# A change to a kernel

A Trainium2 kernel in raw Bass. Each change is traced through the code before it is run; then its result is given, and at the end why.

## The inputs

From the reference program:

~~~python
D_MODEL = 1024
BATCH = 1
SEQ = 512
DEPTH = 1
DEC_BATCH = 8
DEC_SEQ = 8
PAST_LEN = 4096
PAGE_SIZE = 128
D_MIX = D_MODEL
DN_HEADS = 4
DN_DK = 128
DN_DV = 128
DN_QK = DN_HEADS * DN_DK
DN_V = DN_HEADS * DN_DV
DN_CONV = 4
DN_CHUNK = 64
QKV_DIM = 2 * DN_QK + DN_V
SG_GROUPS = 4
SG_CH = (D_MIX - DN_V) // SG_GROUPS
SG_WIDTH = SG_GROUPS * SG_CH
SG_CHUNK = 128
P_IN = QKV_DIM + DN_V + 2 * DN_HEADS + 2 * SG_WIDTH
MEM_LEN = 256
MEM_HEADS = 4
MEM_HD = D_MODEL // MEM_HEADS
PEER_HEADS = 8
PEER_NKEYS = 128
PEER_NEXP = PEER_NKEYS * PEER_NKEYS
PEER_DKEY = 128
PEER_TOPK = 16
PEER_BLOCK = 128
EPS = 1e-6
kernel_name = 'hymba_deltanet_sgu_peer_step'
F32 = jnp.float32
~~~

The reference program's inputs, by name, type and shape:

~~~text
x_prompt: float32 [1, 512, 1024]
x_sample: float32 [8, 8, 1024]
state_delta: float32 [1, 8, 4, 128, 128]
state_conv: float32 [1, 8, 3, 1536]
cache_mem_k: float32 [1, 8, 256, 4, 256]
cache_mem_v: float32 [1, 8, 256, 4, 256]
mem_prompt: float32 [1, 256, 1024]
w_in: float32 [1, 1024, 3080]
conv_w: float32 [1, 4, 1536]
a_log: float32 [1, 4]
dt_bias: float32 [1, 4]
o_norm_g: float32 [1, 128]
sg_ln_g: float32 [1, 4, 128]
sg_ln_b: float32 [1, 4, 128]
sg_w: float32 [1, 4, 128, 128]
sg_b: float32 [1, 4, 128]
w_out: float32 [1, 1024, 1024]
norm_mix_g: float32 [1, 1024]
norm_mem_g: float32 [1, 1024]
mem_norm_g: float32 [1, 1024]
w_mq: float32 [1, 1024, 1024]
w_mk: float32 [1, 1024, 1024]
w_mv: float32 [1, 1024, 1024]
w_mo: float32 [1, 1024, 1024]
norm_ffn_g: float32 [1, 1024]
peer_wq: float32 [1, 1024, 1024]
peer_keys: float32 [1, 8, 2, 128, 64]
peer_u: float32 [1, 16384, 1024]
peer_v: float32 [1, 16384, 1024]
final_norm_g: float32 [1024]
~~~

## The kernel

This version passes the check below. Parts that the changes do not touch are left out, as marked.

~~~python
from contextlib import ExitStack
import numpy as np
import concourse.bass as bass
from concourse import mybir
F32 = mybir.dt.float32
F32R = mybir.dt.float32r
BF16 = mybir.dt.bfloat16
U32 = mybir.dt.uint32
ALU = mybir.AluOpType
ACT = mybir.ActivationFunctionType
AX = mybir.AxisListType.X
P = 128
D = 1024
KT = D // P
# ... lines 15 to 25 left out
NKEY = 128
PH = 8
TOPK = 16
# ... lines 29 to 42 left out
def constant_table():
    t = np.zeros((P, C_N), np.float32)
    s = np.arange(P)[:, None]
    c = np.arange(P)[None, :]
# ... lines 47 to 58 left out
    t[:, C_ROWB:C_ROWB + NB] = s // DS == np.arange(NB)[None, :]
    t[:, C_COLB:C_COLB + NB * NS] = (np.arange(NS)[None, :] // DS == np.arange(NB)[:, None]).reshape(1, -1)
# ... lines 61 to 72 left out
        self.eng, self.sem, self.n = eng, sem, 0
# ... lines 74 to 87 left out
def norm_root(act, cst, ps, n, rstd, sums, roots, bank=0):
    act.wait_ge(sums, 1)
    act.activation(rstd[:, 0:n].rearrange("p (a n) -> p a n", a=2), ps[:, bank:bank + 2, 0:n // 2], ACT.Sqrt,
                   bias=cst[:, C_EPS:C_EPS + 1], scale=1.0 / D).then_inc(roots, 1)
# ... lines 92 to 108 left out
class SplitTiles:
    def __init__(self, nc, ctx, sem, name, first=None):
        sb = lambda n, s, dt=F32: ctx.enter_context(nc.sbuf_tensor(name + n, s, dt))
# ... lines 112 to 115 left out
        else:
            self.hi, self.lo = ([nc.alloc_sbuf_tensor_at(name + n, [P, KT, P], F32R, offset=first + i * 4 * D)[:, :, :]]
                                for i, n in enumerate(("w_hi0", "w_lo0")))
        self.loaded = [sem(f"{name}w_loaded{i}") for i in range(3)]
        self.high, self.low, self.used = sem(name + "w_high"), sem(name + "w_low"), sem(name + "w_used")
# ... lines 121 to 123 left out
    def load(self, sp, m, src):
        if m >= 3:
            sp.wait_ge(self.low, m - 2)
        sp.dma_start(self.raw[:, m % 3], src).then_inc(self.loaded[m % 3], 16)
    def split_high(self, act, m):
        act.wait_ge(self.loaded[m % 3], 16 * (m // 3 + 1))
        if m >= 2:
            act.wait_ge(self.used, m - 1)
        act.copy(self.hi[m % 2], self.raw[:, m % 3]).then_inc(self.high, 1)
    def split_low(self, pool, m):
        pool.wait_ge(self.high, m + 1)
        if m >= 2:
            pool.wait_ge(self.used, m - 1)
        pool.tensor_tensor(self.lo[m % 2], self.raw[:, m % 3], self.hi[m % 2].bitcast(F32), ALU.subtract
                           ).then_inc(self.low, 1)
    def products(self, pe, m, ps, slot, xhi, xlo, chunks=WHOLE, parts=None):
        pe.wait_ge(self.low, m + 1)
# ... lines 141 to 148 left out
def split_input_high(act, x, xhi, ready, high):
    for k in range(KT):
        act.wait_ge(ready, k + 1)
        act.copy(xhi[:, k, :], x[:, k, 0:xhi.shape[2]]).then_inc(high, 1)
def split_input_low(dve, x, xhi, xlo, high, low, k):
    dve.wait_ge(high, k + 1)
    dve.tensor_tensor(xlo[:, k, :], x[:, k, 0:xhi.shape[2]], xhi[:, k, :].bitcast(F32), ALU.subtract
                      ).then_inc(low, 1)
def mixer_inputs(nc, io, sem, hT, cst, gains, rows, ps, cT, zT, vv, gate):
    with ExitStack() as ctx:
        def sb(name, shape, dt=F32):
            return ctx.enter_context(nc.sbuf_tensor("in_" + name, shape, dt))
# ... lines 161 to 173 left out
        h_loaded, loaded = [sem(f"in_h_loaded{i}") for i in range(2)], sem("in_loaded")
        cst_loaded, gains_loaded = sem("in_cst_loaded"), sem("in_gains_loaded")
        squares, sums, roots, normed = sem("in_squares"), sem("in_sums"), sem("in_roots"), sem("in_normed")
        high, low = sem("in_high"), sem("in_low")
# ... lines 178 to 199 left out
        def _(sp):
# ... lines 201 to 208 left out
            sp.dma_start(wab[:, :, :], w_in[:, :, 2048:2056]).then_inc(loaded, 16)
            sp.dma_start(cw[:, :, :], io["conv_w"]).then_inc(loaded, 16)
            sp.dma_start(stc[:, :, :, :], io["state_conv"]).then_inc(loaded, 16)
            sp.dma_start(rows[:, :], io["rows"].partition_broadcast(P)).then_inc(loaded, 16)
# ... lines 213 to 225 left out
        def _(pe):
            pe.wait_ge(cst_loaded, 16)
            norm_sums(pe, cst, nT, ps, NT, squares, sums)
            for i, (kind, x) in enumerate(ITEMS):
# ... lines 230 to 232 left out
                if kind == "ab":
                    pe.wait_ge(loaded, 64)
# ... lines 235 to 239 left out
                elif kind == "tile":
                    tiles.products(pe, x, ps, slot, nhi, nlo, parts=low if x == 0 else None)
# ... lines 242 to 254 left out
        def _(act):
# ... lines 256 to 264 left out
            split_input_high(act, nT, nhi, normed, high)
            act.wait_ge(zeroed, 1)
            act.wait_ge(loaded, 64)
# ... lines 268 to 273 left out
            for i, (kind, x) in enumerate(ITEMS):
# ... lines 275 to 282 left out
                if kind == "ab":
                    act.copy(gate[:, 0:4, :], ps[:, s, 0:32].rearrange("p (i c) -> p i c", c=8))
                    act.copy(gate[0:NS, 4, :], ps[0:NS, s, 32:40]).then_inc(taken, 1)
# ... lines 286 to 290 left out
                elif kind == "turn":
                    for a, (t0, n) in enumerate(TILES[2 * x:2 * x + 2]):
                        ins = act.copy(vv[0:n, 2 * x + a, :], ps[0:n, s + a, :])
                    ins.then_inc(taken, 1)
                elif x < QKV_TILES:
                    act.wait_ge(edges, x + 1)
                    act.copy(pre[:, x % 2, 3:3 + HALF], ps[:, s, 0:HALF])
                    act.copy(pre[:, x % 2, 3 + HALF:3 + SEQ], ps[:, s + 1, 0:SEQ - HALF])
                    act.copy(pre[:, x % 2, 3 + SEQ:].rearrange("p (b t) -> p b t", t=3 + DS)[:, :, 3:],
# ... lines 300 to 320 left out
        def _(dve):
# ... lines 322 to 328 left out
            norm_scale(dve, chain, gains, G_MIX, hT, NT, rstd[:, 0], nT, roots, normed,
                       lambda k: split_input_low(dve, nT, nhi, nlo, high, low, k))
            dve.wait_ge(loaded, 64)
# ... lines 332 to 361 left out
            for m in range(8):
# ... lines 363 to 370 left out
                elif m == 4:
                    chain.after(dve.tensor_tensor(v3, v3, last(st[:, 0, :].unsqueeze(2), P), ALU.subtract))
# ... lines 373 to 391 left out
def mixer_core(nc, io, sem, cst, gains, rows, ps, cT, zT, vv, gate, tiles, stored):
    NTILE = len(TILES)
    with ExitStack() as ctx:
        def sb(name, shape, dt=F32):
            return ctx.enter_context(nc.sbuf_tensor("dl_" + name, shape, dt))
# ... lines 397 to 422 left out
        S = sb("S", [P, 2, H, P])
        loaded, wS_zero, wS_loaded, states = (sem("dl_loaded"), sem("dl_wS_zero"), sem("dl_wS_loaded"),
# ... lines 425 to 456 left out
        def _(sp):
            sp.dma_start(wT[:, :, :], io["sg_wT"].rearrange("g s t -> s g t")).then_inc(loaded, 16)
# ... lines 459 to 698 left out
        def _(act):
            def exps_1(i):
# ... lines 701 to 704 left out
                act.copy(cols[0:n, i, :], ps[0:n, 2, 0:8])
# ... lines 706 to 719 left out
            for j, (l, i) in enumerate(STEPS):
# ... lines 721 to 726 left out
                act.copy(X[0:n, j % 2, :, 0:n], ps[0:n, j % 2, 0:H * n].rearrange("p (h n) -> p h n", h=H)
                         ).then_inc(x_out, 1)
            def take_values(i):
# ... lines 730 to 732 left out
                act.copy(vn[:, i % 2, :, :], ps[:, 1, 0:512].rearrange("p (h v) -> p h v", h=H)).then_inc(vn_ready, 1)
            def take_output(i):
                act.wait_ge(o_mm, i + 1)
                act.copy(cT[:, 8:12, i * P:i * P + P], ps[:, 2, 0:H * P].rearrange("p (h n) -> p h n", h=H)
# ... lines 737 to 761 left out
            act.copy(vns, ps[0:NS, 4, 0:512].rearrange("p (h v) -> p h v", h=H)).then_inc(vns_ready, 1)
# ... lines 763 to 769 left out
            act.copy(cT[:, 8:12, SEQ:NT], ps[:, 5, 0:H * NS].rearrange("p (h n) -> p h n", h=H)).then_inc(os_out, 1)
# ... lines 771 to 778 left out
        def _(dve):
            chain = Chain(dve, dve_seq)
            hn = lambda bank, n, p=P: ps[0:p, bank, 0:H * n].rearrange("p (h n) -> p h n", h=H)
            def decays(i):
                n = TILES[i][1]
                dve.wait_ge(act_a, i + 1)
                for h in range(H):
                    dve.tensor_scalar(dec[i % 2][0:n, h, 0:n], ps[0:n, 7 * (i % 2), h * n:h * n + n],
                                      cols[0:n, i, h:h + 1], 0.0, ALU.subtract, ALU.min)
                dve.tensor_tensor(ecols[0:n, i, 1, :], cols[0:n, i, 4:8], cols[0:n, i, 0:4], ALU.subtract
# ... lines 789 to 821 left out
            dve.wait_ge(loaded, 16)
# ... lines 823 to 826 left out
            for j, (l, i) in enumerate(STEPS):
                n = TILES[i][1]
                if l == 0:
                    dve.wait_ge(x_mm, j + 1)
                    one = over(ident[0:n, 0:n], 1, H)
                    dve.tensor_tensor(Dm[i][0:n, :, 0:n], one, hn(j % 2, n, n), ALU.subtract)
                    dve.tensor_tensor(Em[0:n, i, :, 0:n], one, Mb[0:n, j % 3, :, 0:n], ALU.subtract
# ... lines 834 to 837 left out
                if not final(j):
                    dve.tensor_tensor(Dm[i][0:n, :, 0:n], Dm[i][0:n, :, 0:n], hn(2 + j % 2, n, n), ALU.subtract)
                dve.tensor_tensor(Em[0:n, i, :, 0:n], Em[0:n, i, :, 0:n], hn(4 + j % 2, n, n),
                                  ALU.subtract).then_inc(de_done, 1)
# ... lines 842 to 856 left out
            def remainder(i):
# ... lines 858 to 863 left out
                dve.tensor_tensor(R[:, :, :], bv[:, i], t3, ALU.subtract).then_inc(r_ready, 1)
# ... lines 865 to 880 left out
            def sample_remainder():
# ... lines 882 to 885 left out
                dve.tensor_tensor(Rs, bv[0:NS, 4], t3, ALU.subtract).then_inc(rs_ready, 1)
# ... lines 887 to 929 left out
def mixer_output(nc, io, sem, hT, ps, cT, tiles, stored):
    with ExitStack() as ctx:
# ... lines 932 to 934 left out
        high, low, added = sem("ou_high"), sem("ou_low"), sem("ou_added")
# ... lines 936 to 947 left out
        def _(act):
            for k in range(KT):
                act.copy(ohi[:, k, :], cT[:, 8 + k, :]).then_inc(high, 1)
# ... lines 951 to 955 left out
        def _(pe):
            for m in range(KT):
                if m >= 4:
                    pe.wait_ge(added, m - 3)
                tiles.products(pe, m, ps, m % 4, ohi, olo, parts=None if m else low)
        @block.vector
        def _(dve):
            for k in range(KT):
                dve.wait_ge(high, k + 1)
                dve.tensor_tensor(olo[:, k, :], cT[:, 8 + k, :], ohi[:, k, :].bitcast(F32), ALU.subtract
                                  ).then_inc(low, 1)
# ... lines 967 to 969 left out
def memory_attention(nc, io, sem, hT, cst, gains, ps):
# ... lines 971 to 976 left out
    with ExitStack() as ctx:
        def sb(name, shape, dt=F32):
            return ctx.enter_context(nc.sbuf_tensor("at_" + name, shape, dt))
# ... lines 980 to 984 left out
        mv = sb("mv", [P, 2, D])
# ... lines 986 to 1002 left out
        high, low = sem("at_high"), sem("at_low")
# ... lines 1004 to 1052 left out
        def _(pe):
# ... lines 1054 to 1069 left out
            for m in range(MEMORY, QUERY):
# ... lines 1071 to 1076 left out
                tiles.products(pe, m, ps, m % 4, nhi, nlo, parts=low if m == MEMORY else None)
# ... lines 1078 to 1110 left out
            def mix(i):
# ... lines 1112 to 1122 left out
                for b in range(NB):
# ... lines 1124 to 1127 left out
                    for h in range(4):
                        for m in range(2):
                            mm = pe.matmul(ps[0:NS, 4 + h // 2, (h % 2) * 256:(h % 2 + 1) * 256],
                                           qm[:, b % 2, 2 * h + m], vc[:, m * D + h * 256:m * D + (h + 1) * 256],
# ... lines 1132 to 1161 left out
        def _(act):
# ... lines 1163 to 1169 left out
            for m in range(QUERY):
                tiles.split_high(act, m + 2)
                act.wait_ge(tiles.used, m + 1)
                if m < MEMORY:
                    dst = mkT if m < KT else mvT
                    act.copy(dst[:, m % KT], ps[:, m % 4, 0:MEM]).then_inc(taken, 1)
                else:
                    act.copy(in2(qT[:, m - MEMORY]), pair(ps, m, NT)).then_inc(taken, 1)
                if m < KT:
                    act.activation(qT[:, m, :], hT[:, m, :], ACT.Square).then_inc(squares, 1)
                elif m < MEMORY:
                    if m == KT:
                        norm_root(act, cst, ps, NT, rstd, sums, roots, 4)
                    elif KT + 2 <= m < KT + 6:
                        for k in range(2 * (m - KT - 2), 2 * (m - KT - 1)):
                            act.wait_ge(normed, k + 1)
                            act.copy(nhi[:, k, :], qT[:, k, :]).then_inc(high, 1)
            def turn_out(i):
# ... lines 1188 to 1191 left out
                act.copy(probT[:, i % 2, :, 0:n].rearrange("p (a j) n -> p a j n", a=2),
                         ps[:, 2:4, :].rearrange("p a (j n) -> p a j n", j=4)[:, :, :, 0:n]).then_inc(turned_out, 1)
            def mix_high(i):
                t0, n = TILES[i]
                bank = 4 if i < LAST else 6
                if i == LAST:
                    act.wait_ge(cache_used, 2 * NB)
                    act.copy(mixed_s.rearrange("p (a n) -> p a n", a=2), ps[0:NS, 4:6, :]).then_inc(sample_out, 1)
                act.wait_ge(mixed, i + 1)
                act.copy(nhi[:, :, t0:t0 + n].rearrange("p (a j) n -> p a j n", a=2),
# ... lines 1202 to 1225 left out
        def _(dve):
# ... lines 1227 to 1236 left out
            for k in range(KT):
                split_input_low(dve, qT, nhi, nlo, high, low, k)
# ... lines 1239 to 1242 left out
            def mix_low(i):
# ... lines 1244 to 1247 left out
                dve.tensor_tensor(view(nlo), ps[:, bank:bank + 2, :].rearrange("p a (j n) -> p a j n", j=4)[:, :, :, 0:n],
                                  view(nhi).bitcast(F32), ALU.subtract).then_inc(mixed_low, 1)
# ... lines 1250 to 1283 left out
ND = 384
DT = ND // P
G0 = ND
NG = 2 * P
X0 = NT - NG
PICKS = PH * TOPK
SPICKS = PICKS // 2
NPICK = PICKS + SPICKS
LOWEST = -3.0e38
class Gather:
    FIXED = 5
    SLOTS = 7
    def __init__(self, nc, ctx, sem, hT):
        sb = lambda n, s, dt=F32: ctx.enter_context(nc.sbuf_tensor("ga_" + n, s, dt))
        self.ring = sb("ring", [P, self.FIXED, 2 * D])
        h_flat = hT[:, :, :].rearrange("p k n -> p (k n)")
        self.slots = [self.ring[:, i] for i in range(self.FIXED)] + \
                     [h_flat[:, i * 2 * D:(i + 1) * 2 * D] for i in range(self.SLOTS - self.FIXED)]
        self.flat = self.ring[:, :, :].rearrange("p a b -> p (a b)")
        self.x = sb("x", [P, 2, D])
        self.idx = sb("idx", [P, NPICK], U32)
# ... lines 1305 to 1311 left out
    def u(self, n):
        return self.slots[n % self.SLOTS][:, 0:D]
    def v(self, n):
        return self.slots[n % self.SLOTS][:, D:2 * D]
# ... lines 1316 to 1331 left out
    def add(self, dve, n, acc):
# ... lines 1333 to 1335 left out
        if n == PICKS:
# ... lines 1337 to 1344 left out
class Found:
    def __init__(self, nc, ctx, sem):
        place = ctx.enter_context(nc.sbuf_tensor("found", [P, 2, 16 * DT + 24, TOPK], F32))
        self.place = place[:, :, :, :].rearrange("p q r a -> p (q r a)")
        self.best = place[:, 0]
        self.where = place[:, 1].bitcast(U32)
# ... lines 1351 to 1381 left out
def peer_scores(nc, io, sem, hT, cst, gains, ps, xhi, xlo, scores, gather, found, early):
    with ExitStack() as ctx:
        def sb(name, shape, dt=F32):
            return ctx.enter_context(nc.sbuf_tensor("ps_" + name, shape, dt))
# ... lines 1386 to 1389 left out
        qS = gather.x[:, 1, :].rearrange("p (h t) -> p h t", h=PH)
        rstd = gather.x[:, 0, 0:NT]
        tiles = SplitTiles(nc, ctx, sem, "ps_")
        kbd = sb("kbd", [P, PH, 2 * NKEY])
        roots, normed = sem("ps_roots"), sem("ps_normed")
        taken, low, g_high, g_low = sem("ps_taken"), sem("ps_low"), sem("ps_g_high"), sem("ps_g_low")
        keys_zero, keys_loaded = sem("ps_keys_zero"), sem("ps_keys_loaded")
        score_mm, score_out, high, dve_seq = (sem("ps_score_mm"), sem("ps_score_out"), sem("ps_high"),
                                              sem("ps_dve_seq"))
        doubled, q_zero = sem("ps_doubled"), sem("ps_q_zero")
        turned, turned_out, acc_ready, saved = (sem("ps_turned"), sem("ps_turned_out"), sem("ps_acc_ready"),
                                                sem("ps_saved"))
        ident = cst[:, C_ID:C_ID + P]
        block = ctx.enter_context(nc.Block())
        @block.sync
        def _(sp):
            w = io["peer_wq"].rearrange("(k p) c -> p k c", p=P)
            for m in range(KT):
                tiles.load(sp, m, w[:, :, m * P:(m + 1) * P])
                if m == 3:
                    sp.wait_ge(keys_zero, 1)
                    sp.dma_start(kbd[0:64, :, 0:NKEY], io["keysT"][0:64]).then_inc(keys_loaded, 16)
# ... lines 1412 to 1419 stand in the diff
            pool.memset(kbd[:, :, :], 0.0).then_inc(keys_zero, 1)
            pool.memset(qS[:, :, :], 0.0).then_inc(q_zero, 1)
            for m in range(KT):
                tiles.split_low(pool, m)
            pool.wait_ge(early.high, 1)
            pool.tensor_tensor(early.ulo[:, 0], early.u[:, 0], early.uhi[:, 0].bitcast(F32), ALU.subtract
                               ).then_inc(early.low, 1)
        @block.tensor
        def _(pe):
            def products(m):
                if m >= 2:
                    pe.wait_ge(taken, m - 1)
                pe.wait_ge(tiles.low, m + 1)
                for k in range(KT):
                    if m == 0:
                        pe.wait_ge(low, k + 1)
# ... lines 1436 to 1459 left out
            head_scores(PH - 1)
            pe.wait_ge(score_out, PH)
# ... lines 1462 to 1472 left out
        def _(act):
            act.activation(rstd.rearrange("p (a n) -> p a n", a=2), ps[:, 6:8, 0:HALF], ACT.Sqrt,
                           bias=cst[:, C_EPS:C_EPS + 1], scale=1.0 / D).then_inc(roots, 1)
            tiles.split_high(act, 0)
            tiles.split_high(act, 1)
            for k in range(KT):
                act.wait_ge(normed, k + 1)
                act.copy(xhi[:, k, :], nT[:, k, 0:ND]).then_inc(high, 1)
                act.copy(ghi[:, k, :], nT[:, k, X0:NT]).then_inc(g_high, 1)
            def take_scores(h):
                act.wait_ge(score_mm, h + 1)
                ins = act.copy(scores[:, 0:16 * (DT + 1), :].rearrange("p (t r) k -> p t r k", r=16)[:, :, 2 * h:2 * h + 2, :],
                               ps[:, 6:8, :].rearrange("p a (t r k) -> p (a t) r k", t=2, r=2))
                if h >= 4:
                    r = 16 * (DT + 1) + 2 * (h - 4)
                    ins = act.copy(scores[:, r:r + 2, :].rearrange("p r k -> p (r k)"), ps[:, 5, 0:256])
                ins.then_inc(score_out, 1)
            act.wait_ge(q_zero, 1)
            for m in range(KT):
# ... lines 1492 to 1494 left out
                act.copy(qT[:, m, 0:X0], ps[:, 2 * (m % 2), 0:X0])
                s = NS * (m // 4)
                act.copy(qS[:, m, s:s + NS], ps[:, 2 * (m % 2) + 1, NG - NS:NG])
                act.copy(qT[:, m, X0:NT], ps[:, 2 * (m % 2) + 1, 0:NG]).then_inc(taken, 1)
                if m:
                    take_scores(m - 1)
            take_scores(PH - 1)
            act.wait_ge(early.loaded[0], 16)
            act.copy(early.uhi[:, 0], early.u[:, 0]).then_inc(early.high, 1)
            for i in range(2):
                act.wait_ge(turned, i + 1)
                act.copy(gather.x[:, i, :], bank_pair(ps, 4 + 2 * i)).then_inc(turned_out, 1)
        @block.vector
        def _(dve):
            chain = Chain(dve, dve_seq)
            def lows(k):
                dve.wait_ge(high, k + 1)
                dve.tensor_tensor(xlo[:, k, :], nT[:, k, 0:ND], xhi[:, k, :].bitcast(F32), ALU.subtract
                                  ).then_inc(low, 1)
                dve.wait_ge(g_high, k + 1)
                dve.tensor_tensor(glo[:, k, :], nT[:, k, X0:NT], ghi[:, k, :].bitcast(F32), ALU.subtract
# ... lines 1516 to 1526 left out
QUADS = ND // 4
EARLY = 36
LATE = 34
LOOP_PICKS = EARLY + QUADS // PER_STEP + LATE
SLOTS = 72
FIRST_PICK = 13
VECTOR_LOW = FIRST_SPREAD + QUADS // PER_STEP + 2
def pick_step(n):
    if n < EARLY - 2:
        return FIRST_PICK + 11 * n // 9
    if n < EARLY:
        return FIRST_SPREAD - 1
    if n < LOOP_PICKS - LATE:
        return FIRST_SPREAD + n - EARLY
    return FIRST_SPREAD + QUADS // PER_STEP + 9 * (n - LOOP_PICKS + LATE) // 8
class FirstU:
# ... lines 1543 to 1552 stand in the diff
        flat = scores[:, :, :].rearrange("p c k -> p (c k)")
        self.w = flat[:, 0:8 * ND].rearrange("p (s b t) -> p s b t", s=2, b=4)
        self.g = flat[:, 8 * ND:16 * ND].rearrange("p (s k b t) -> p s k b t", s=2, k=ND // 32, b=4)
        self.v = flat[:, 16 * ND:16 * ND + 2 * D].rearrange("p (e d) -> p e d", e=2)
        self.w_loaded = [sem(f"po_w_loaded{i}") for i in range(2)]
        self.g_loaded = [sem(f"po_g_loaded{i}") for i in range(2)]
        self.v_loaded = [sem(f"po_v_loaded{i}") for i in range(2)]
        self.h_stored = [sem(f"ex_h_stored{i}") for i in range(2)]
        self.weighted = sem("po_weighted")
    def load_w(self, sp, io, i):
        for c in range(2):
            sp.wait_ge(self.h_stored[c], 16 * i)
        sp.dma_start(self.w[:, i % 2], io["acts"][i - 1]).then_inc(self.w_loaded[i % 2], 16)
    def load_g(self, sp, io, i):
        q = (i - 1) % (NKEY // 4)
        sp.dma_start(self.g[:, i % 2], io["gates"].rearrange("k p e t -> p k e t")[:, :, 4 * q:4 * q + 4, :]
                     ).then_inc(self.g_loaded[i % 2], 16)
    def weigh(self, dve, s, b0, b1):
        x = self.w[:, s, b0:b1].rearrange("p b (k t) -> p b k t", t=32)
        return dve.tensor_tensor(x, x, self.g[:, s, :, b0:b1].rearrange("p k b t -> p b k t"), ALU.mult)
def peer_experts(nc, io, sem, cst, ps, xhi, xlo, scores, gather, found, output, early):
    NG_QUADS = 8
# ... lines 1575 to 1586 stand in the diff
        digits = cst[:, C_IOTA:C_IOTA + TOPK + 1]
        picks = sb("picks", [P, DT, 3, PICKS])
# ... lines 1589 to 1595 stand in the diff
        l_flat = s_flat[:, 16 * DT * P:16 * (DT + 1) * P]
        cand = l_flat[:, 0:PH * SLOTS].rearrange("p (h c) -> p h c", h=PH)
        quads = [found.place[:, 0:1024], found.place[:, 1024:2048], s_flat[:, 64 * P:72 * P]]
        hot = [x.rearrange("p (i t k) -> p i t k", i=2, t=4) for x in quads]
        u_loaded, high, low = early.loaded, early.high, early.low
        products, gelus = sem("ex_products"), sem("ex_gelus")
        h_stored = output.h_stored
        seq, chosen, dropped, exps, gated = (sem("ex_seq"), sem("ex_chosen"), sem("ex_dropped"), sem("ex_exps"),
                                             sem("ex_gated"))
        turned, turned_out = sem("ex_turned"), sem("ex_turned_out")
        hots, scaled, spread_mm, spread_out = (sem("ex_hots"), sem("ex_scaled"), sem("ex_spread_mm"),
                                               sem("ex_spread_out"))
        spread_stored = [sem(f"ex_spread_stored{i}") for i in range(2)]
        ident = cst[:, C_ID:C_ID + P]
# ... lines 1610 to 1620 stand in the diff
            sp.dma_start(output.v[:, :, :], io["peer_v"].rearrange("(p e) d -> p e d", p=P)[:, NKEY - 4:NKEY - 2, :]
                         ).then_inc(output.v_loaded[0], 16)
            output.load_w(sp, io, 1)
            output.load_g(sp, io, 1)
        @block.gpsimd
        def _(pool):
            def rest(j):
# ... lines 1628 to 1634 stand in the diff
                before = n - gather.SLOTS
                step = 8 if before < 0 else pick_step(min(before + 2, LOOP_PICKS - 1)) + 1
                at.setdefault(min(step, NKEY), []).append(n)
            rest(1)
            for j in range(NKEY + 1):
                x = j - FIRST_SPREAD
                if 0 < x < QUADS // PER_STEP:
                    pool.wait_ge(hots, PER_STEP * (x + 1))
                if 0 < x <= QUADS // PER_STEP:
                    rest(j + 1)
                if j + 2 < VECTOR_LOW and not 0 <= x < QUADS // PER_STEP:
                    rest(j + 2)
                for n in at.get(j, []):
                    if n == 0:
                        pool.wait_ge(chosen, 1)
                    elif n == PICKS:
                        pool.wait_ge(chosen, 2)
                    gather.fetch(pool, io, n)
# ... lines 1653 to 1662 stand in the diff
                    ins = act.activation(hot[q % 3][:, 1, t], hot[q % 3][:, 1, t], ACT.Copy,
                                         scale=pickT[:, 2, 4 * q + t:4 * q + t + 1])
                ins.then_inc(scaled, 1)
            def evict(q):
                g = q // NG_QUADS
                act.wait_ge(spread_mm, q + 1)
                if q % NG_QUADS == 0 and g >= 2:
                    act.wait_ge(spread_stored[g % 2], 16 * (g // 2))
                c = 4 * (q % NG_QUADS)
                act.copy(spread[g % 2][:, :, c:c + 4], ps[:, 2 + q % 2, :].rearrange("p (t e) -> p e t", t=4)
                         ).then_inc(spread_out, 1)
            at = {}
            for n in range(LOOP_PICKS):
                at.setdefault(pick_step(n), []).append(n)
            first(1)
            for j in range(NKEY + 1):
                if j >= 1:
                    act.wait_ge(products, j)
                    c = (j - 1) // 2 % 2
                    if j - 1 == NKEY - 4:
                        for i in range(2):
                            act.wait_ge(spread_stored[i], 16 * (ND // 64))
                    elif (j - 1) % 2 == 0 and 4 <= j - 1 < NKEY - 4:
                        act.wait_ge(h_stored[c], 16 * ((j - 1) // 4))
                    dst = h[:, c, (j - 1) % 2] if j - 1 < NKEY - 4 else output.w[:, 0, j - 1 - NKEY + 4]
                    act.activation(dst, ps[:, (j - 1) % 2, 0:ND], ACT.Gelu_apprx_tanh).then_inc(gelus, 1)
                if j + 2 < NKEY:
                    first(j + 2)
                if j % 2 == 0 and 0 < j <= NKEY - 4:
                    act.wait_ge(gelus, j)
                    c = (j // 2 - 1) % 2
                    act.dma_start(io["acts"][(j - 2) // 4, :, 2 * c:2 * c + 2, :], h[:, c]).then_inc(h_stored[c], 16)
# ... lines 1695 to 1697 left out
                if j == FIRST_SPREAD - 2:
                    act.wait_ge(dropped, 2)
                    act.activation(drops[:, :], drops[:, :], ACT.Exp).then_inc(exps, 1)
                if j == FIRST_SPREAD:
                    scale(0)
                    scale(1)
                for x in range(PER_STEP):
                    q = PER_STEP * (j - FIRST_SPREAD) + x
                    if 0 < q <= QUADS:
                        evict(q - 1)
                    if 0 <= q < QUADS - 2:
                        scale(q + 2)
                    if q > 0 and q % NG_QUADS == 0 and q <= QUADS:
                        g = q // NG_QUADS - 1
                        act.wait_ge(spread_out, q)
                        act.dma_start(io["gates"][g], spread[g % 2]).then_inc(spread_stored[g % 2], 16)
                for n in at.get(j, []):
                    gather.weigh(act, n)
        @block.tensor
        def _(pe):
            def quad(q):
                pe.wait_ge(scaled, q + 1)
                if q >= 2:
                    pe.wait_ge(spread_out, q - 1)
                for t in range(4):
                    mm = pe.matmul(ps[:, 2 + q % 2, t * P:(t + 1) * P], hot[q % 3][:, 0, t], hot[q % 3][:, 1, t],
                                   start=True, stop=True)
                mm.then_inc(spread_mm, 1)
            for j in range(NKEY):
                if j == FIRST_SPREAD:
                    pe.wait_ge(gated, 2)
                    for t in range(DT):
                        if t >= 2:
                            pe.wait_ge(turned_out, t - 1)
                        for q in range(3):
                            mm = pe.transpose(ps[:, 2 + t % 2, q * P:(q + 1) * P], picks[:, t, q, :], ident)
                        mm.then_inc(turned, 1)
                    pe.wait_ge(turned_out, DT)
                pe.wait_ge(low, j + 1)
                if j >= 2:
                    pe.wait_ge(gelus, j - 1)
                for k in range(KT):
                    for n, (w, x) in enumerate(((uhi, xhi), (uhi, xlo), (ulo, xhi))):
                        mm = pe.matmul(ps[:, j % 2, 0:ND], w[:, j % 3, k, :], x[:, k, :],
# ... lines 1742 to 1748 left out
        def _(dve):
# ... lines 1750 to 1765 left out
            def select(row, nh, drop, out, between):
                nj = nh * TOPK
# ... lines 1768 to 1776 left out
                for c in range(nh):
                    ins = dve.max(top[:, c, 0:8], cand[:, c, :])
                after(ins, True)
                for c in range(nh):
                    ins = dve.max_index(topi[:, c, 0:8], top[:, c, 0:8], cand[:, c, :])
                after(ins, True)
                for c in range(nh):
                    ins = dve.match_replace(cand[:, c, :], top[:, c, 0:8], cand[:, c, :], LOWEST)
                after(ins, True)
                between(4)
                for c in range(nh):
                    ins = dve.max(top[:, c, 8:16], cand[:, c, :])
                after(ins, True)
                for c in range(nh):
                    ins = dve.max_index(topi[:, c, 8:16], top[:, c, 8:16], cand[:, c, :])
                after(ins, True)
                between(5)
                dve.tensor_tensor(drop, top[:, 0:nh, :], last(top[:, 0:nh, 0:1], TOPK), ALU.subtract)
                flat = topi[:, 0:nh, :].rearrange("p h a -> p (h a)")
                c3, p2 = code[:, :, 0:nj], power[:, :, 0:nj]
                dve.tensor_scalar(c3[:, 0], flat, TOPK - 1, TOPK, ALU.bitwise_and, ALU.bitwise_or)
# ... lines 1798 to 1803 left out
                after(dve.tensor_scalar(c3[:, 1], c3[:, 2], TOPK - 1, None, ALU.bitwise_and))
# ... lines 1805 to 1807 left out
                eq = l_flat[:, 0:nj * TOPK].rearrange("p (j a) -> p j a", a=TOPK)
                e4 = eq.rearrange("p (h j) a -> p h j a", h=nh)
                for q in range(2):
                    after(dve.tensor_tensor(eq, last(p2[:, q].bitcast(F32).unsqueeze(2), TOPK),
                                            over(digits[:, 1 - q:1 - q + TOPK], 1, nj), ALU.is_equal))
                    after(dve.tensor_tensor(e4, e4, over(wheref[:, 0:nh, q, :], 2, TOPK), ALU.mult))
# ... lines 1814 to 1817 left out
            heads = lambda ap: ap.rearrange("p (h a) -> p h a", a=TOPK)
            def list_rows(c0, n):
                dve.scalar_tensor_tensor(out=gather.idx[:, c0:c0 + n], in0=gpick[0][:, 0:n], scalar=float(NKEY),
                                         in1=gpick[1][:, 0:n], op0=ALU.mult, op1=ALU.add).then_inc(chosen, 1)
            SAMPLE = 16 * (DT + 1)
            found.stage(dve, scores, [16 * DT + 2 * h for h in range(FOUND_HEADS, PH)] +
                        [SAMPLE + 2 * (h - 4) for h in range(FOUND_HEADS, PH)])
            select(16 * DT, PH, heads(gather.gate[:, 0:PICKS]), gpick, nothing)
            list_rows(0, PICKS)
            dve.wait_ge(chosen, 1)
            select(SAMPLE, PH // 2, heads(gather.gate[:, PICKS:NPICK]), gpick, nothing)
            list_rows(PICKS, SPICKS)
            dve.tensor_copy(idle[:, 0:1], idle[:, 1:2]).then_inc(dropped, 1)
            def norm_gates(d, nh, out, k):
# ... lines 1832 to 1834 left out
                dve.tensor_tensor(out, d, last(total[:, 1, 0:nh].unsqueeze(2), TOPK), ALU.mult).then_inc(gated, 1)
            at = [0]
            def two_picks(i):
                for n in range(at[0], min(at[0] + 2, EARLY - 2)):
                    pick(n)
                at[0] = min(at[0] + 2, EARLY - 2)
            found.stage(dve, scores, [16 * t + 2 * h for t in range(2) for h in range(FOUND_HEADS, PH)])
            g = heads(gather.gate[:, :])
            norm_gates(g, NPICK // TOPK, g, 1)
            two_picks(0)
            for t in range(DT):
                if t == 2:
                    found.stage(dve, scores, [16 * t + 2 * h for h in range(PH)], two_picks)
                select(16 * t, PH, heads(drops[:, t * PICKS:(t + 1) * PICKS]), [picks[:, t, q, :] for q in range(2)], two_picks)
            for n in range(at[0], EARLY - 2):
# ... lines 1850 to 1855 left out
            dve.tensor_tensor(picks[:, :, 2, :].rearrange("p i (h a) -> p i h a", a=TOPK),
                              d3.rearrange("p (i h) a -> p i h a", h=PH),
                              last(total[:, 1, :].rearrange("p (i h) -> p i h", h=PH).unsqueeze(3), TOPK),
# ... lines 1859 to 1861 left out
            for t in range(DT):
                dve.wait_ge(turned, t + 1)
                dve.tensor_copy(pickT[:, :, t * P:(t + 1) * P],
                                ps[:, 2 + t % 2, 0:3 * P].rearrange("p (q t) -> p q t", q=3)).then_inc(turned_out, 1)
            dve.wait_ge(turned_out, DT)
            for q in range(QUADS):
                if q >= 3:
                    dve.wait_ge(spread_mm, q - 2)
                dve.tensor_tensor(hot[q % 3][:, 0], over(iota, 1, 4), last(pickT[:, 0, 4 * q:4 * q + 4].unsqueeze(2), P),
                                  ALU.is_equal)
                dve.tensor_tensor(hot[q % 3][:, 1], over(iota, 1, 4), last(pickT[:, 1, 4 * q:4 * q + 4].unsqueeze(2), P),
                                  ALU.is_equal).then_inc(hots, 1)
                if q % PER_STEP == PER_STEP - 1:
                    pick(EARLY + q // PER_STEP)
            dve.wait_ge(low, VECTOR_LOW)
            lows = VECTOR_LOW
# ... lines 1878 to 1884 stand in the diff
                    rest(lows)
                    lows += 1
                pick(n)
            for j in range(lows, NKEY):
                rest(j)
            for n in range(LOOP_PICKS - 2, LOOP_PICKS):
                gather.add(dve, n, acc)
            dve.wait_ge(output.g_loaded[0], 16)
            dve.wait_ge(gelus, NKEY - 1)
            output.weigh(dve, 0, 0, 3).then_inc(output.weighted, 1)
def peer_output(nc, io, sem, cst, ps, scores, gather, found, first):
    GROUPS = NKEY // 4
    HC = ND + NS
    with ExitStack() as ctx:
        def sb(name, shape, dt=F32):
            return ctx.enter_context(nc.sbuf_tensor("po_" + name, shape, dt))
        v_late = sb("v", [P, 2, D])
        v_pairs = [first.v, v_late]
        v = lambda e: v_pairs[e // 2 % 2][:, e % 2]
        vhi = sb("vhi", [P, 4, D], F32R)
        vlo = sb("vlo", [P, 4, D], F32R)
        w = first.w
        whi = sb("whi", [P, 2, 4, ND], F32R)
        hC = sb("hC", [P, KT, HC])
        wlo = sb("wlo", [P, 2, 4, ND], F32R)
        acc_s, gain = found.place[:, 0:D], found.place[:, D:2 * D]
        y3 = sb("y3", [P, D])
# ... lines 1912 to 1923 left out
        pick_of = [None] * NKEY
# ... lines 1925 to 1927 left out
        DONE3 = next(e for e in range(NKEY) if pick_of[e] == PICKS + 2) + 2
# ... lines 1929 to 1933 left out
        def _(sp):
            def load_v(m):
                if m >= 4:
                    sp.wait_ge(v_low, m - 2)
                c = (m - 4) % NKEY
# ... lines 1939 to 1945 left out
            for e in range(NKEY):
                if e == 5:
                    for c in range(2):
                        sp.wait_ge(first.h_stored[c], 16 * (NKEY // 4 - 1))
                if e in (5, 7, 9, 11):
                    k = e - 5
                    sp.dma_start(hC[:, k:k + 2, 0:ND], io["saved"][:, k:k + 2, 0:ND]).then_inc(h_loaded, 16)
                    sp.dma_start(hC[:, k:k + 2, ND:HC], io["saved"][:, k:k + 2, SEQ:NT]).then_inc(h_loaded, 16)
                if e == 19:
                    sp.dma_start(gain[:, :], io["final_g"].partition_broadcast(P)).then_inc(gain_loaded, 16)
                if e % 2 == 0 and e + 4 < NKEY:
# ... lines 1957 to 1969 left out
        def root(act, i):
            n = size_of(i)
            if i == 0:
                act.wait_ge(gather.summed, PICKS)
# ... lines 1974 to 1978 left out
            act.activation(stat[0:n, 1, i:i + 1], stat[0:n, 0, i:i + 1], ACT.Sqrt, bias=cst[0:n, C_EPS:C_EPS + 1],
                           scale=1.0 / D).then_inc(roots, 1)
        @block.scalar
        def _(act):
            def high(e):
# ... lines 1984 to 1986 left out
                act.copy(vhi[:, e % 4], v(e)).then_inc(v_high, 1)
            def first_w(q):
# ... lines 1989 to 1991 left out
                act.copy(whi[:, q % 2], w[:, q % 2]).then_inc(w_high, 1)
            high(0)
            for b in range(4):
                act.wait_ge(weighted, 1 if b < 3 else 2)
                act.copy(whi[:, 0, b], w[:, 0, b]).then_inc(w_high, 1)
            high(1)
            high(2)
            for e in range(NKEY):
                if e + 3 < NKEY:
                    high(e + 3)
# ... lines 2002 to 2010 left out
        def _(pe):
            for e in range(NKEY):
# ... lines 2013 to 2015 left out
                for t in range(DT):
                    for n, (x, y) in enumerate(((whi, vhi), (whi, vlo), (wlo, vhi))):
                        for a in range(2):
                            mm = pe.matmul(ps[:, 2 * t + a, :], x[:, s, e % 4, t * P:(t + 1) * P],
                                           y[:, e % 4, a * 512:(a + 1) * 512], start=(e == 0 and n == 0),
                                           stop=(e == NKEY - 1 and n == 2), skip_group_check=True)
                    if e == NKEY - 1:
                        mm.then_inc(whole, 1)
                if e < NKEY - 1:
# ... lines 2025 to 2033 left out
            for a in range(2):
                pe.matmul(ps[0:NS, 6 + a, :], cst[:, C_FOLD:C_FOLD + NS], acc_s[:, a * 512:(a + 1) * 512],
                          start=True, stop=False, skip_group_check=True)
                for k in range(4):
                    mm = pe.matmul(ps[0:NS, 6 + a, k * P:(k + 1) * P], hC[:, 4 * a + k, ND:HC], ident,
# ... lines 2039 to 2041 left out
        def _(dve):
# ... lines 2043 to 2047 left out
            def rest_w(q):
                dve.wait_ge(w_high, q + 4)
                dve.tensor_tensor(wlo[:, q % 2], w[:, q % 2], whi[:, q % 2].bitcast(F32), ALU.subtract
                                  ).then_inc(w_low, 1)
            def rest(e):
                dve.wait_ge(v_high, e + 1)
                dve.tensor_tensor(vlo[:, e % 4], v(e), vhi[:, e % 4].bitcast(F32), ALU.subtract
                                  ).then_inc(v_low, 1)
            def target(n):
                return bank_pair(ps, 6) if n < PICKS else acc_s[:, :]
# ... lines 2058 to 2066 left out
            for b in range(4):
                dve.wait_ge(w_high, b + 1)
                dve.tensor_tensor(wlo[:, 0, b], w[:, 0, b], whi[:, 0, b].bitcast(F32), ALU.subtract).then_inc(w_low, 1)
                if b in (1, 2):
                    rest(b)
            for e in range(NKEY):
                if e % 4 == 0 and e // 4 + 1 < GROUPS:
                    weigh(e // 4 + 1)
                if e + 3 < NKEY:
# ... lines 2076 to 2079 left out
                if n is not None:
                    gather.product(dve, n, gather.x[:, 0 if n < PICKS else 1, :])
# ... lines 2082 to 2090 left out
def build(nc, io):
    with ExitStack() as ctx:
        def sb(name, shape, dt=F32):
            return ctx.enter_context(nc.sbuf_tensor(name, shape, dt))
        held = []
        def sem(name):
            held.append(nc.alloc_semaphore(name=name))
            return held[-1]
# ... lines 2099 to 2121 left out
        with ExitStack() as peer:
            gather = Gather(nc, peer, sem, hT)
            found = Found(nc, peer, sem)
            scores = peer.enter_context(nc.sbuf_tensor("scores", [P, 16 * DT + 24, NKEY], F32))
            with ExitStack() as dense:
                xhi = dense.enter_context(nc.sbuf_tensor("xhi", [P, KT, ND], F32R))
                xlo = dense.enter_context(nc.sbuf_tensor("xlo", [P, KT, ND], F32R))
                first = Firsts(sem, scores)
                early = FirstU(nc, sem)
                peer_scores(nc, io, sem, hT, cst, gains, ps, xhi, xlo, scores, gather, found, early)
                peer_experts(nc, io, sem, cst, ps, xhi, xlo, scores, gather, found, first, early)
            peer_output(nc, io, sem, cst, ps, scores, gather, found, first)
def feature_major(a):
    a = np.asarray(a)
    return np.ascontiguousarray(a.T.reshape(-1, P, a.shape[0]).transpose(1, 0, 2))
def token_major(a):
    return np.ascontiguousarray(a.transpose(2, 1, 0).reshape(a.shape[2], -1))
def layouts(x):
    g = lambda a: np.asarray(a).reshape(-1, P).T
    return {
        "xT": feature_major(np.concatenate([np.asarray(x["x_prompt"]).reshape(SEQ, D),
                                            np.asarray(x["x_sample"]).reshape(NS, D)])),
        "consts": constant_table(),
        "gains": np.ascontiguousarray(np.concatenate(
            [g(x[k]) for k in ("norm_mix_g", "norm_mem_g", "mem_norm_g", "norm_ffn_g", "final_norm_g", "o_norm_g")], 1)),
        "rows": np.concatenate([np.asarray(x[k]).reshape(-1) for k in
                                ("a_log", "dt_bias", "sg_ln_g", "sg_ln_b", "sg_b")]),
        "w_in": np.asarray(x["w_in"])[0],
        "w_out": np.asarray(x["w_out"])[0],
        "conv_w": np.ascontiguousarray(np.asarray(x["conv_w"])[0].T.reshape(QKV_TILES, P, CONV).transpose(1, 0, 2)),
        "state_conv": np.ascontiguousarray(np.asarray(x["state_conv"])[0].transpose(2, 0, 1)
                                           .reshape(QKV_TILES, P, NB, 3).transpose(1, 0, 2, 3)),
        "sg_wT": np.ascontiguousarray(np.asarray(x["sg_w"])[0].transpose(0, 2, 1)),
        "state_delta": np.asarray(x["state_delta"])[0],
        "memT": feature_major(np.asarray(x["mem_prompt"])[0]),
        **{k: np.asarray(x[k])[0] for k in ("w_mq", "w_mk", "w_mv", "w_mo")},
        "cacheT": np.ascontiguousarray(np.asarray(x["cache_mem_k"])[0].reshape(NB, MEM, KT, P).transpose(0, 3, 2, 1)),
# ... lines 2159 to 2165 stand in the diff
    }
OUTPUTS = {
    "y": (NT, D), "delta_prompt": (P, H, P), "conv_prompt": (P, QKV_TILES, 3), "mem_k": (P, KT, MEM),
    "mem_v": (P, 2, D), "delta_sample": (P, H, NB, P), "conv_sample": (P, QKV_TILES, NB, 3), "vrows": (NS, 512),
}
def make(nc, x):
    arrays = layouts(x)
    io = {n: nc.dram_tensor("in_" + n, list(a.shape), F32, kind="ExternalInput").ap() for n, a in arrays.items()}
    io |= {n: nc.dram_tensor("out_" + n, list(s), F32, kind="ExternalOutput").ap() for n, s in OUTPUTS.items()}
    io["acts"] = nc.dram_tensor("acts", [NKEY // 4, P, 4, ND], F32, kind="Internal").ap()
    io["gates"] = nc.dram_tensor("gates", [ND // 32, P, P, 32], F32, kind="Internal").ap()
    io["saved"] = nc.dram_tensor("saved", [P, KT, NT], F32, kind="Internal").ap()
    build(nc, io)
    return {"in_" + n: a for n, a in arrays.items()}
def kernel(**inputs):
# ... lines 2181 to 2185 left out
    o = {n: np.asarray(r["out_" + n]) for n in OUTPUTS}
    y = o["y"]
    rows_of = lambda a: a.transpose(2, 1, 0).reshape(a.shape[2], -1)
    return (
        y[:SEQ].reshape(1, SEQ, D),
        y[SEQ:].reshape(NB, DS, D),
        np.ascontiguousarray(o["delta_prompt"].transpose(1, 0, 2))[None, None],
        np.ascontiguousarray(rows_of(o["conv_prompt"])).reshape(1, 1, 3, -1),
        np.ascontiguousarray(token_major(o["mem_k"])).reshape(1, 1, MEM, 4, 256),
        np.ascontiguousarray(o["mem_v"].transpose(1, 0, 2)).reshape(1, 1, MEM, 4, 256),
        np.ascontiguousarray(o["delta_sample"].transpose(2, 1, 0, 3))[None],
        np.ascontiguousarray(o["conv_sample"].transpose(2, 3, 1, 0)).reshape(1, NB, 3, -1),
        o["vrows"].reshape(1, NB, DS, 512),
    )
~~~

## The check

Each version is built for the chip and then run in the instruction-level simulator with its race detector on. The run must end, and the outputs must be finite and agree with the reference within bounds. A version can fail by a data race, a semaphore race, a deadlock, NaN or inf, wrong values, a read of memory that it has not written, or a refusal by the build. The simulator fills memory that was never written with NaN and refuses most reads of bytes that still belong to an earlier tile.

## Change 1, to the kernel above

~~~diff
--- before.py
+++ after.py
@@ -1412,8 +1412,7 @@
                     sp.dma_start(kbd[64:P, :, NKEY:2 * NKEY], io["keysT"][64:P]).then_inc(keys_loaded, 16)
             sp.dma_start(io["saved"], hT[:, :, :]).then_inc(saved, 16)
             sp.wait_ge(tiles.used, KT)
-            for j in range(2):
-                sp.dma_start(early.u[:, j], io["uT"][j]).then_inc(early.loaded[j], 16)
+            sp.dma_start(early.u[:, 0:2], io["uT"][0]).then_inc(early.loaded[0], 16)
             sp.wait_ge(saved, 16)
         @block.gpsimd
         def _(pool):
@@ -1543,10 +1542,10 @@
     def __init__(self, nc, sem):
         place = -(-nc.sbuf_base // 32) * 32
         at = lambda n, s, dt, o: nc.alloc_sbuf_tensor_at("ex_first_" + n, s, dt, offset=place + o)
-        self.u = at("u", [P, 3, KT, P], F32, 0)
-        self.uhi = at("uhi", [P, 3, KT, P], F32R, 12 * D)
-        self.ulo = at("ulo", [P, 3, KT, P], F32R, 24 * D)
-        self.loaded = [sem(f"ex_u_loaded{i}") for i in range(3)]
+        self.uhi = at("uhi", [P, 3, KT, P], F32R, 0)
+        self.ulo = at("ulo", [P, 3, KT, P], F32R, 12 * D)
+        self.u = at("u", [P, 4, KT, P], F32, 24 * D)
+        self.loaded = [sem(f"ex_u_loaded{i}") for i in range(2)]
         self.high, self.low = sem("ex_high"), sem("ex_low")
 class Firsts:
     def __init__(self, sem, scores):
@@ -1575,12 +1574,14 @@
     with ExitStack() as ctx:
         def sb(name, shape, dt=F32):
             return ctx.enter_context(nc.sbuf_tensor("ex_" + name, shape, dt))
-        sb("u_place", [P, 9, KT, P])
+        sb("u_place", [P, 10, KT, P])
         u, uhi, ulo = early.u, early.uhi, early.ulo
         h = sb("h", [P, 2, 2, ND])
-        top = sb("top", [P, PH, TOPK])
-        topi = sb("topi", [P, PH, TOPK], U32)
-        code = sb("code", [P, 3, PICKS], U32)
+        pickT = sb("pickT", [P, 3, ND])
+        lists = pickT[:, :, :].rearrange("p q t -> p (q t)")
+        top = lists[:, 0:PICKS].rearrange("p (h a) -> p h a", a=TOPK)
+        topi = lists[:, PICKS:2 * PICKS].bitcast(U32).rearrange("p (h a) -> p h a", a=TOPK)
+        code = lists[:, 2 * PICKS:5 * PICKS].bitcast(U32).rearrange("p (q j) -> p q j", q=3)
         power = ps[:, 3, 2 * PICKS:4 * PICKS].bitcast(U32).rearrange("p (q j) -> p q j", q=2)
         second = ps[:, 3, 0:PICKS].rearrange("p (h a) -> p h a", a=TOPK)
         wheref = ps[:, 3, 0:PH * 2 * TOPK].rearrange("p (h q a) -> p h q a", q=2, a=TOPK)
@@ -1589,7 +1590,6 @@
         drops = sb("drops", [P, DT * PICKS])
         gpick = [ps[:, 2, 0:PICKS], sb("gpick", [P, PICKS])[:, :]]
         total = sb("total", [P, 2, DT * PH])
-        pickT = sb("pickT", [P, 3, ND])
         idle = sb("idle", [P, 2])
         s_flat = scores[:, :, :].rearrange("p c k -> p (c k)")
         spread = [s_flat[:, i * 32 * P:(i + 1) * 32 * P].rearrange("p (e t) -> p e t", t=32) for i in range(2)]
@@ -1610,11 +1610,11 @@
         block = ctx.enter_context(nc.Block())
         @block.sync
         def _(sp):
-            for j in range(NKEY):
-                if j + 2 < NKEY:
-                    if j >= 1:
-                        sp.wait_ge(low, j)
-                    sp.dma_start(u[:, (j + 2) % 3], io["uT"][j + 2]).then_inc(u_loaded[(j + 2) % 3], 16)
+            for m in range(1, NKEY // 2):
+                if m >= 2:
+                    sp.wait_ge(low, 2 * m - 2)
+                c = 2 * (m % 2)
+                sp.dma_start(u[:, c:c + 2], io["uT"][m]).then_inc(u_loaded[m % 2], 16)
             for c in range(2):
                 sp.wait_ge(spread_stored[c], 16 * (ND // 64))
             output.load_g(sp, io, 0)
@@ -1628,7 +1628,7 @@
                 pool.wait_ge(high, j + 1)
                 if j >= 3:
                     pool.wait_ge(products, j - 2)
-                pool.tensor_tensor(ulo[:, j % 3], u[:, j % 3], uhi[:, j % 3].bitcast(F32), ALU.subtract
+                pool.tensor_tensor(ulo[:, j % 3], u[:, j % 4], uhi[:, j % 3].bitcast(F32), ALU.subtract
                                    ).then_inc(low, 1)
             at = {}
             for n in range(LOOP_PICKS + 4):
@@ -1653,10 +1653,10 @@
         @block.scalar
         def _(act):
             def first(j):
-                act.wait_ge(u_loaded[j % 3], 16 * (j // 3 + 1))
+                act.wait_ge(u_loaded[j // 2 % 2], 16 * (j // 4 + 1))
                 if j >= 3:
                     act.wait_ge(products, j - 2)
-                act.copy(uhi[:, j % 3], u[:, j % 3]).then_inc(high, 1)
+                act.copy(uhi[:, j % 3], u[:, j % 4]).then_inc(high, 1)
             def scale(q):
                 act.wait_ge(hots, q + 1)
                 for t in range(4):
@@ -1878,7 +1878,7 @@
             def rest(j):
                 dve.wait_ge(high, j + 1)
                 dve.wait_ge(products, j - 2)
-                dve.tensor_tensor(ulo[:, j % 3], u[:, j % 3], uhi[:, j % 3].bitcast(F32), ALU.subtract
+                dve.tensor_tensor(ulo[:, j % 3], u[:, j % 4], uhi[:, j % 3].bitcast(F32), ALU.subtract
                                   ).then_inc(low, 1)
             for n in range(LOOP_PICKS - LATE, LOOP_PICKS):
                 while lows < min(pick_step(n) + 2, NKEY):
@@ -2159,7 +2159,7 @@
         "cache_v": np.ascontiguousarray(np.asarray(x["cache_mem_v"])[0].reshape(NB, 2, P, D).transpose(0, 2, 1, 3)),
         "peer_wq": np.asarray(x["peer_wq"])[0],
         "keysT": np.ascontiguousarray(np.asarray(x["peer_keys"])[0].transpose(1, 3, 0, 2).reshape(P, PH, NKEY)),
-        "uT": np.ascontiguousarray(np.asarray(x["peer_u"])[0].reshape(NKEY, NKEY, KT, P).transpose(1, 3, 2, 0)),
+        "uT": np.ascontiguousarray(np.asarray(x["peer_u"])[0].reshape(NKEY, NKEY // 2, 2, KT, P).transpose(1, 4, 2, 3, 0)),
         "peer_v": np.asarray(x["peer_v"])[0],
         "uv": np.concatenate([np.asarray(x["peer_u"])[0], np.asarray(x["peer_v"])[0]], 1),
         "final_g": np.asarray(x["final_norm_g"]),
~~~

### Trace

1. The diff, hunk by hunk.
 - `peer_scores`, sync: two loads of `early.u` become one, `early.u[:, 0:2]` from `io["uT"][0]`, on `early.loaded[0]`.
 - `FirstU`: `uhi` moves to byte 0, `ulo` to 12*D, `u` to 24*D with 4 slots; `loaded` has 2 semaphores instead of 3.
 - `peer_experts` buffers: `u_place` grows from 9 to 10 slots. `top`, `topi` and `code` become views of `pickT`, whose allocation moves up.
 - `peer_experts`, sync: pair loads for m = 1..63, waiting for `low`.
 - Pool `rest`, Activation `first`, Vector `rest`: `u[:, j % 4]`; `first` waits on `u_loaded[j // 2 % 2]`.
 - `layouts`: `uT` is arranged in pairs.

2. Layout of `uT`. Before, `[b, p, k, a]`. Now reshape `(a, m, e, k, p)` with transpose `(1, 4, 2, 3, 0)` gives `[m, p, e, k, a]`, b = 2m + e. `io["uT"][m]` is [128, 2, 8, 128], the shape of `u[:, c:c+2]`. `c = 2 * (m % 2)` puts tile 2m in slot 2m % 4: tile 2 in slot 2, tile 4 in slot 0, tile 127 (m = 63) in slot 3. Readers use `j % 4`, which agrees.

3. Load counts. Tiles 0 and 1 wait for `loaded[0]` at 16, supplied by the early pair. Tiles 2, 3: `loaded[1]` at 16 (m = 1). Tiles 4, 5: `loaded[0]` at 16*(4//4+1) = 32 (m = 2). Tile 127: 127//2 % 2 = 1, 16*(31+1) = 512; odd m from 1 to 63 make 32 loads, 512. The counts agree.

4. Can a load overwrite a slot in use, or can two loads share a semaphore in flight? Load m replaces pair m-2, tiles 2m-4 and 2m-3. `sp.wait_ge(low, 2 * m - 2)` means lows 0..2m-3 are finished; each low waited for `high`, hence for the Activation copy. m = 2 waits for 2, m = 32 for 62, m = 63 for 124. Those copies themselves waited for load m-2 on the same semaphore, so two loads on one semaphore are never in flight together. The Trainium skill's DMA page warns that sharing lets a full count be met early; here the full earlier count has been consumed first.

5. Can the pair wait close a cycle? Tile 2m needs low 2m-3. At Activation step j = 2m-2, `products >= j` has already passed, so tile j-1 = 2m-3 had its low. The load can then be issued before `first(j+2)` is satisfied. For the odd tile the data is already in the same pair. The Vector takeover keeps `dve.wait_ge(low, VECTOR_LOW)`, and the waits in its `rest` are still only for `high` and earlier products. No cycle follows.

6. Memory in the expert phase. `uhi` is 12 KiB at 0, `ulo` at 12 KiB, `u` 16 KiB at 24 KiB, ending at 40 KiB; `u_place` is 10*4096 = 40 KiB. No overlap with `h` follows. Load m = 1 fills slots 2 and 3, bytes 32 to 40 KiB, only inside the expert block, after the scores block.

7. Memory in the scores phase. These addresses alias the scratch of `peer_scores`. The early load now fills 24..32 KiB after `tiles.used >= KT`, where formerly it filled 0..8 KiB. What lives there? Lines 1386 to 1389 are left out, so exact positions cannot be stated. `SplitTiles` has three 4 KiB raw slots and two each of hi and lo, 28 KiB in all, with `kbd` (8 KiB) after it. If `ghi` and `glo` (8*256*4 = 8 KiB each) come first, tiles cover 16..44 KiB and `kbd` starts at 44 KiB. The load then hits only raw, hi or lo tiles, all dead once the last product is counted: PE waited for `tiles.low`, which waited for `high` and for the loads. If nothing came before the tiles, `kbd` would start at 28 KiB and be overwritten while `head_scores` reads it. The printed lines do not show that arrangement: `ghi` and `glo` are live while `scores` is being written, and `xhi`, `xlo` and `hT` are occupied too, so separate space for them is natural.

8. The other early writes. `uhi[:, 0]` goes to 0..4 KiB, which the old code overwrote by DMA even sooner. `ulo[:, 0]` goes to 12..16 KiB, which the old Activation copy wrote; Pool now writes it after `early.high`, raised by an Activation copy that follows `take_scores(PH - 1)`. Both are no earlier than the old accesses, and the order passes through a semaphore.

9. Space. The expert phase gains 4096 bytes and loses 512 + 512 + 1536, net +1536. Its sum is 40960 + 6144 (`h`) + 4608 (`pickT`) + 4608 (`picks`) + 1536 (`drops`) + 512 + 192 + 8 = 58568, and with `xhi`, `xlo` (24576) 83144. `peer_output`, after those two are released, allocates 8192 + 16384 + 16384 + 12288 + 14336 + 12288 + 4096 = 83968 from the same base, the small `stat` aside. A passing phase already goes higher, so the growth fits, small padding included.

10. `pickT` aliasing. It has 1152 words; `top` takes 0..127, `topi` 128..255, `code` 256..639. The shapes are [8, 16], [8, 16] and [3, 128], as before. The bitcast keeps 4-byte words and all operands start at word multiples in SBUF. The printed users are Vector instructions inside `select`, each writing before reading.

11. Does a `pickT` write meet live lists? The first write follows `dve.wait_ge(turned, t + 1)`; PE raises `turned` only after `pe.wait_ge(gated, 2)`, raised by Vector after all selections. Activation reads `pickT` in `scale` only after `hots`. No selection follows, so the lifetimes are disjoint. The values that outlive selection sit in `picks`, `drops`, `gpick` and gather buffers.

12. Tail of the sync queue. It formerly ended waiting for low 125, now 124. The next DMA into `scores` space is guarded by both `spread_stored` waits and `load_w` by `h_stored`; `u` shares no bytes with those destinations. The weaker last wait removes no needed order.

13. Weighing. Counts, slots, layout, lifetimes and space agree. The riskiest new access is the early pair at 24..32 KiB, closed by `sp.wait_ge(tiles.used, KT)` provided that range holds split tiles; the unseen allocation order leaves some doubt. The forecast is a pass.

Verdict before the run: it passes the check (chance of passing: 85 in 100).

### Result

The version failed with a data race.

~~~text
RaceCondition: Single-core race (core 0)
WRITE(po_wlo) without proper synchronization with prior op READ(ex_h) that updates ex_h_stored0 to 496, but this WRITE only waited on ex_h_stored0 >= 480 since its last clear or decrement (44 increments before that are not counted). The prior op is SDMA packets on HWDGE queue of Activation (qActDynamicHW) engines 0,1,2,3,4,5,6,7,8,9,10,11,12,13,14,15 (#72 on engine 0).
Prior Instruction I-10201 : ACT DMACopy wait:S[ex_gelus]>=122 out=[dt.float32@acts_set+5898240:[[1536, 128], [1, 768]]] in=[dt.float32@ex_h_set:[[1536, 128], [1, 768]]] queue=qActDynamicHW mode=Copy oob_is_err=True cce_op=AluOpType.bypass single_packet=False ant_dge_precooked=True  update:S[ex_h_stored0]+=16
Current Instruction I-19800 : DVE TensorTensor wait:S[po_w_high]>=1 out=[dt.float32r@po_wlo_set:[[3072, 128], [1, 384]]] in=[dt.float32@scores_set:[[9216, 128], [1, 384]], dt.float32@po_whi_set:[[3072, 128], [1, 384]]] op=AluOpType.subtract  update:S[po_w_low]++1
Prior Instruction Traceback:
  File
~~~

## Trying a fix

The DVE write of `wlo[:, 0, 0]` overlaps `h`, which the Activation queue may still be reading for `io["acts"]`. That store belongs to `j` = 122: it waits for `gelus` 122, fills the first half of group 30 and raises `h_stored[0]` to 496. The writer is ordered only after 480, the count of the last reuse wait. From the base that both phases share, `xhi` and `xlo` take 24576 bytes. `u_place` with 9 slots put `h` at 61440..67584, inside `hC` (53248..67584), whose loads wait for 496 at `e == 5`. With 10 slots `h` is at 65536..71680, over `wlo` from 67584. Step 9 compared totals only. A repair can put all of `h` under storage guarded by that wait. Swapping `wlo` and `hC` does so without a new wait.

~~~diff
--- before.py
+++ after.py
@@ -1906,6 +1906,6 @@
         w = first.w
         whi = sb("whi", [P, 2, 4, ND], F32R)
+        wlo = sb("wlo", [P, 2, 4, ND], F32R)
         hC = sb("hC", [P, KT, HC])
-        wlo = sb("wlo", [P, 2, 4, ND], F32R)
         acc_s, gain = found.place[:, 0:D], found.place[:, D:2 * D]
         y3 = sb("y3", [P, D])
~~~

`wlo` takes 53248..65536, over slots 1 to 3 of `u`, whose last loads DVE has followed through `high`. `hC` takes 65536..79872 and covers all of `h`; its loads follow both `h_stored` counts of 496. The total stays 83968, `stat` aside. The new risk is `hC` over `pickT` and part of `picks`, used by engines in the previous block, likely closed at its end as the old `whi` over `uhi` needed. A further hidden fault is possible, but a pass is likely. Chance of passing: 90 in 100.

The patched version passed the check.

The run confirms that with `hC` over `h` no race is left; the patched version was not run on a chip. That `pickT` and `picks` are free when `hC` is loaded rests on the order between the two blocks, which the printed lines show only in part; the run reported no race there. The patch cures the fault: the existing waits for 496 now cover every reuse of `h`. It adds no wait and gives up no part of the change. Waits for 496 on both `h_stored` semaphores before Activation's first `whi` copy would be another place. No hunk of the change was tested alone.

## Why change 1 failed

The deciding rule, from the message, is that an engine's write over bytes which a DMA reads must be ordered after that DMA's full completion. Before the change `h` lay wholly inside `hC`, whose loads follow `sp.wait_ge(first.h_stored[c], 16 * (NKEY // 4 - 1))`. The Trainium skill's DMA page names the completion semaphore, at its full count, as the ordering that a kernel author has; without that wait a late store on a chip could carry `wlo` bytes into `acts`. How often was not measured.

The trace in hindsight. Step 9 is correct in its arithmetic but stopped short at "allocates 8192 + 16384 + 16384 + 12288 + 14336 + 12288 + 4096 = 83968 from the same base". It used these sizes only for capacity and never asked which buffer lies under the moved `h`. Its own prefix sums already held both start addresses, so the overlap of 4096 bytes was computable there. The Vector `wlo` loop waits only for `w_high` before its first write, and no printed wait in Activation's expert code goes beyond 480 for c = 0.

Step 6 stopped at "No overlap with `h` follows", which holds inside the expert phase but not in the next one. Step 13 then said that lifetimes agree, which is false for `h` against `wlo`, and named the early pair as the riskiest access, although the moved DMA source was riskier. The counts in steps 3 and 4 stand. The patched version keeps the early pair as it was and passes.

To carry over. When a buffer grows and shifts a DMA source allocated after it, compute the source's new bytes against the next phase's buffers, and check that each new overwriter is ordered after the last completion increment, since an old wait may guard only the former neighbour.
